# A change to a kernel

A Trainium2 kernel in Tile. Each change is traced through the code before it is run; then its result is given, and at the end why.

## The inputs

From the reference program:

~~~python
D_MODEL = 1024
BATCH = 1
SEQ = 256
DEPTH = 2
CHUNK = 64
Q_BLOCK = 128
EPS = 1e-6
GLA_HEADS = 4
GLA_DK = 64
GLA_DV = 128
GLA_RANK = 16
GLA_TAU = 16.0
DSA_HEADS = 4
DSA_HD = 128
IDX_HEADS = 8
IDX_HD = 64
TOPK_MAX = 256
DIFF_HEADS = 4
DIFF_HD = 64
BR_W = 512
N_BRANCH = 3
SIZES = [
    GLA_HEADS * GLA_DK, GLA_HEADS * GLA_DK, GLA_HEADS * GLA_DV, GLA_RANK, BR_W,
    DSA_HEADS * DSA_HD, DSA_HEADS * DSA_HD, DSA_HEADS * DSA_HD,
    IDX_HEADS * IDX_HD, IDX_HD, IDX_HEADS, BR_W,
    DIFF_HEADS * 2 * DIFF_HD, DIFF_HEADS * 2 * DIFF_HD, DIFF_HEADS * 2 * DIFF_HD, BR_W,
    N_BRANCH * D_MODEL,
]
N_IN = int(sum(SIZES))
SPLIT_AT = [int(s) for s in np.cumsum(SIZES)[:-1]]
kernel_name = "hybrid_gla_dsa_diff_chunk_causal"
F32 = jnp.float32
_drawn_inputs = setup_inputs
def setup_inputs(seed: int = 0) -> dict:
    key = jax.random.key(seed)
    ks = jax.random.split(key, 16)
    nrm = jax.random.normal
    L = DEPTH
    return {
        "x": nrm(ks[0], (BATCH, SEQ, D_MODEL), F32),
        "norm_g": 1.0 + 0.02 * nrm(ks[1], (L, D_MODEL), F32),
        "w_in": nrm(ks[2], (L, D_MODEL, N_IN), F32) * D_MODEL ** -0.5,
        "gla_wa2": nrm(ks[3], (L, GLA_RANK, GLA_HEADS * GLA_DK), F32) * GLA_RANK ** -0.5,
        "gla_ba": 1.0 + 0.1 * nrm(ks[4], (L, GLA_HEADS * GLA_DK), F32),
        "gla_norm_g": 1.0 + 0.02 * nrm(ks[5], (L, GLA_DV), F32),
        "dsa_qn_g": 1.0 + 0.02 * nrm(ks[6], (L, DSA_HD), F32),
        "dsa_kn_g": 1.0 + 0.02 * nrm(ks[7], (L, DSA_HD), F32),
        "diff_qn_g": 1.0 + 0.02 * nrm(ks[8], (L, DIFF_HD), F32),
        "diff_kn_g": 1.0 + 0.02 * nrm(ks[9], (L, DIFF_HD), F32),
        "diff_lq1": 0.1 * nrm(ks[10], (L, DIFF_HD), F32),
        "diff_lk1": 0.1 * nrm(ks[11], (L, DIFF_HD), F32),
        "diff_lq2": 0.1 * nrm(ks[12], (L, DIFF_HD), F32),
        "diff_lk2": 0.1 * nrm(ks[13], (L, DIFF_HD), F32),
        "w_br": nrm(ks[14], (L, N_BRANCH, BR_W, D_MODEL), F32) * BR_W ** -0.5,
        "w_out": nrm(ks[15], (L, D_MODEL, D_MODEL), F32) * D_MODEL ** -0.5,
    }
def setup_inputs(seed=0):
    import zlib
    import numpy as np
    out = dict(_drawn_inputs(seed))
    spreads = {}
    factors = {'gla_norm_g': 5.429,
     'dsa_qn_g': 8.0,
     'dsa_kn_g': 8.0,
     'diff_qn_g': 6.161,
     'diff_kn_g': 6.248,
     'diff_lq1': 3.288,
     'diff_lk1': 4.727,
     'diff_lq2': 8.0,
     'diff_lk2': 8.0}
    for name, (base, spread) in spreads.items():
        noise = np.random.default_rng([zlib.crc32(name.encode()), seed]).standard_normal(out[name].shape)
        drawn = base * np.exp(spread * noise) if base else spread * noise
        out[name] = __import__('jax').numpy.asarray(drawn.astype(out[name].dtype))
    for name, factor in factors.items():
        out[name] = (out[name] * factor).astype(out[name].dtype)
    return out
~~~

## The kernel

This version passes the check below.

~~~python
import math
from contextlib import ExitStack
import concourse.bass as bass
import concourse.tile as tile
from concourse import mybir
from concourse._compat import with_exitstack
F32 = mybir.dt.float32
F32R = mybir.dt.float32r
BF16 = mybir.dt.bfloat16
AF = mybir.ActivationFunctionType
OP = mybir.AluOpType
AX = mybir.AxisListType.X
PSUM = bass.MemoryType.PSUM
L, T, D, BR = 2, 256, 1024, 512
NB = 3
P = 128
NOSYNC = mybir.DependencyInfo(mybir.DependencyClass.NoSync, mybir.DependencyReason.DATA)
CH = 512
KD8 = D // P
EPS = 1e-6
SMALL = 104
TOPK = 64
HALVES = ((slice(0, 64), slice(64, 128)), (slice(64, 128), slice(0, 64)))
NEG = -1e30
MASKED = -3.0e38
TAKEN = -3.4028234e38
COL = dict(gq=0, gk=256, gv=512, ga=1024, gz=1040, bq=1552, bk=2064, bv=2576, iq=3088, ik=3600,
           iw=3664, bz=3672, cq=4184, ck=4696, cv=5208, cz=5720, gate=6232)
ORDER = ["bq", "cq", "ck", "gate2", "cz", "bk", "cv", "gq", "iq", "bv", "gv", "gz", "bz", "gate0", "gate3",
         "gate4", "br0", "gate5", "gate1", "br1", "out00", "out10", "out01", "out11"]
BRANCHES = (0, 2, 1)
UNIT, NUNIT = {}, 0
for _c in ORDER:
    UNIT[_c] = NUNIT
    NUNIT += 2 * NB if _c.startswith("br") else 2 if _c.startswith("out") else 4
def columns(*widths):
    at, res = 0, {}
    for name, w in widths:
        res[name] = (at, at + w)
        at += w
    return res, at
PK, NPK = columns(("ind", 2), ("qg", L), ("kg", L), ("dqg", L), ("dkg", L), ("glag", L * P))
PT, NPT = columns(("m0", P), ("m1", P), ("lam", L * 4 * 64))
HOLD = 3
MERGE_WAIT = 4
WARM = 10
AHEAD1 = 2
FIRST = 1
Y = dict(sm0=0, qk0=1, qk=3, dsa0=6, dec0=8, diff0=1, gla0=0, att0=3, top=1, blog=2, bpT=11, by=6, clog=4,
         cpT=2, cy=2, za=17, q2=5, st=27, go=9)
BUFS = dict(w2=6, kp=25, w4=6, ev=2, raw=5, wt=6, ahead=21)
@with_exitstack
def trunk(ctx: ExitStack, tc: tile.TileContext, x_in, units, wsmall, eye, pack, ptmp, wa2b, out):
    nc = tc.nc
    V, A, G, TE = nc.vector, nc.scalar, nc.gpsimd, nc.tensor
    cp = ctx.enter_context(tc.tile_pool(name="cp", bufs=1))
    wp = ctx.enter_context(tc.tile_pool(name="wp", bufs=1))
    sp = ctx.enter_context(tc.tile_pool(name="sp", bufs=1))
    pp = ctx.enter_context(tc.tile_pool(name="pp", bufs=4, space=PSUM))
    cnt = [0]
    def nm(s):
        cnt[0] += 1
        return f"{s}_{cnt[0]}"
    def w2(shape, dt=F32, n="w2"):
        return sp.tile(shape, dt, tag="w2", bufs=BUFS["w2"], name=nm(n))
    def ev(shape, dt=F32, n="ev"):
        return sp.tile(shape, dt, tag="ev", bufs=BUFS["ev"], name=nm(n))
    def kp(shape, dt=F32, n="kp"):
        return sp.tile(shape, dt, tag="kp", bufs=BUFS["kp"], name=nm(n))
    def w4(shape, dt=F32, n="w4"):
        return sp.tile(shape, dt, tag="w4", bufs=BUFS["w4"], name=nm(n))
    def tiny(w, n="t"):
        return sp.tile([P, w], F32, tag="tiny", bufs=24, name=nm(n))
    def pj(shape, n="pj"):
        return pp.tile(shape, F32, tag="pj", bufs=4, name=nm(n))
    def at(shape, n="at"):
        return pp.tile(shape, F32, tag="at", bufs=4, name=nm(n))
    x = cp.tile([P, 2, D], F32, name="x")
    HV = [slice(h * 512, h * 512 + 512) for h in range(2)]
    def xload(t):
        for h in HV:
            nc.sync.dma_start(x[:, t, h], x_in[t * P:(t + 1) * P, h])
    eyeg = cp.tile([P, P + L * KD8], F32, name="eyeg")
    ident, gT = eyeg[:, :P], eyeg[:, P:]
    half = cp.tile([P, 16], F32, name="half")
    warm = cp.tile([P, 16], F32, name="warm")
    pk = cp.tile([P, NPK], F32, name="pk")
    wah = cp.tile([P, L, 256], F32R, name="wah")
    wal = cp.tile([P, L, 256], F32R, name="wal")
    def pkc(name, a=0, b=None):
        s, e = PK[name]
        return pk[:, s + a:(e if b is None else s + b)]
    def ptc(pt, name, a=0, b=None):
        s, e = PT[name]
        return pt[:, s + a:(e if b is None else s + b)]
    class Stream:
        def __init__(self):
            self.made, self.splits, self.after = [], [], {}
        def hold(self, j, evac):
            if j < len(self.splits):
                for a, b in zip(self.splits[j], evac):
                    tc.add_manual_dep(a.ins, b.ins.name, NOSYNC, reason="order")
            else:
                self.after[j] = evac
        def need(self, i, ahead=None):
            ahead = BUFS["ahead"] if ahead is None else ahead
            while len(self.made) < min(L * NUNIT, i + 1 + ahead):
                j = len(self.made)
                raw = wp.tile([P, 1024], F32, tag="raw", bufs=BUFS["raw"], name=nm("raw"))
                nc.sync.dma_start(raw, units[j])
                hi = wp.tile([P, 1024], F32R, tag="whi", bufs=BUFS["wt"], name=nm("whi"))
                lo = wp.tile([P, 1024], F32R, tag="wlo", bufs=BUFS["wt"], name=nm("wlo"))
                self.splits.append((A.activation(hi, raw, AF.Copy), V.tensor_sub(lo, raw, hi.bitcast(F32))))
                if j in self.after:
                    self.hold(j, self.after[j])
                self.made.append((hi.rearrange("p (k n) -> p k n", k=2), lo.rearrange("p (k n) -> p k n", k=2)))
            return self.made[i]
    ws = Stream()
    class Flow:
        def __init__(self):
            self.tasks, self.done = [], set()
        def start(self, gen, wait, need=()):
            self.tasks.append([wait, set(need), gen])
        def pump(self):
            for task in list(self.tasks):
                if not task[1] <= self.done:
                    continue
                if task[0] > 0:
                    task[0] -= 1
                    continue
                try:
                    task[0] = next(task[2]) - 1
                except StopIteration:
                    self.tasks.remove(task)
        def until(self, marks):
            while not marks <= self.done:
                self.pump()
    flow = Flow()
    def mm3(ps, lh, ll, rh, rl, first, last):
        TE.matmul(ps, lh, rh, start=first, stop=False)
        TE.matmul(ps, lh, rl, start=False, stop=False)
        TE.matmul(ps, ll, rh, start=False, stop=last)
    def rstd(ss, n, dim):
        v, r = tiny(n, "v"), tiny(n, "r")
        G.tensor_scalar(v, ss, 1.0 / dim, EPS, op0=OP.mult, op1=OP.add)
        G.tensor_tensor(r, v, half[:, :n], op=OP.pow)
        return r
    def split(ps, shape, n, mk=None):
        mk = mk or w2
        hi, lo = mk(shape, F32R, n + "h"), mk(shape, F32R, n + "l")
        A.activation(hi, ps, AF.Copy)
        V.tensor_sub(lo, ps, hi.bitcast(F32))
        return hi, lo
    hTh = cp.tile([P, KD8, T], F32R, name="hTh")
    hTl = cp.tile([P, KD8, T], F32R, name="hTl")
    ss = [cp.tile([P, 2], F32, name=f"ss{t}") for t in range(2)]
    def sumsq(t, hf):
        junk = w2([P, 512], BF16, "junk")
        A.activation(junk, x[:, t, HV[hf]], AF.Square, scale=1.0 / math.sqrt(D), accum_out=ss[t][:, hf:hf + 1])
    def norm_in(l, t):
        v, r = tiny(1, "v"), tiny(1, "r")
        V.scalar_tensor_tensor(v, ss[t][:, 0:1], EPS, ss[t][:, 1:2], op0=OP.add, op1=OP.add)
        G.tensor_tensor(r, v, half[:, :1], op=OP.pow)
        tt = slice(t * P, t * P + P)
        for hf in range(2):
            h = w2([P, 512], F32, "h")
            V.tensor_scalar_mul(h, x[:, t, HV[hf]], r)
            ps = at([P, 4, P], "hps")
            for j in range(4):
                TE.transpose(ps[:, j], h[:, j * P:(j + 1) * P], ident)
            for j in range(4):
                k = 4 * hf + j
                g = gT[:, l * KD8 + k:l * KD8 + k + 1]
                e = (A.activation(hTh[:, k, tt], ps[:, j], AF.Copy, scale=g),
                     V.scalar_tensor_tensor(hTl[:, k, tt], ps[:, j], g, hTh[:, k, tt].bitcast(F32),
                                            op0=OP.mult, op1=OP.subtract))
        if t == 0:
            ws.hold(l * NUNIT + HOLD, e)
    def project(jobs):
        for ps, lhs, u, r, nk, ts in jobs:
            for i in r:
                wh, wl = ws.need(u + i)
                for kk in range(2):
                    k = 2 * i + kk
                    for t in ts:
                        mm3(ps[t], *lhs(k, t), wh[:, kk], wl[:, kk], k == 0, k == nk - 1)
                    flow.pump()
    def hT(k, t):
        return hTh[:, k, t * P:(t + 1) * P], hTl[:, k, t * P:(t + 1) * P]
    def accs(c):
        return [pj([P, CH], c) for _ in range(2)]
    def proj(c, base, nu=4, lhs=hT, u=None):
        ps = accs(c)
        project([(ps, lhs, base + UNIT[c] if u is None else u, range(nu), 2 * nu, (0, 1))])
        return ps
    def proj_first(base):
        p0, p1 = accs(ORDER[0]), accs(ORDER[1])
        u0, u1 = base + UNIT[ORDER[0]], base + UNIT[ORDER[1]]
        project([(p0, hT, u0, range(4), KD8, (0,)), (p1, hT, u1, range(AHEAD1), KD8, (0,)),
                 (p0, hT, u0, range(4), KD8, (1,))])
        yield p0
        project([(p1, hT, u1, range(AHEAD1), KD8, (1,)), (p1, hT, u1, range(AHEAD1, 4), KD8, (0, 1))])
        yield p1
    def headnorm(ps, nh, dh):
        sq = ev([P, CH], F32, "sq")
        A.activation(sq, ps, AF.Square)
        ss = tiny(nh, "ss")
        V.tensor_reduce(ss, sq.rearrange("p (h d) -> p h d", h=nh), axis=AX, op=OP.add)
        r = rstd(ss, nh, dh)
        n = ev([P, CH], F32, "qn")
        V.tensor_tensor(n.rearrange("p (h d) -> p h d", h=nh), ps.rearrange("p (h d) -> p h d", h=nh),
                        r.unsqueeze(2).to_broadcast([P, nh, dh]), op=OP.mult)
        return n
    def transposed(n):
        ps = at([P, 4, P], "qkT")
        for b in range(4):
            TE.transpose(ps[:, b], n[:, b * P:(b + 1) * P], ident)
        return ps
    def qkT(n, gain, hi, lo):
        ps = transposed(n)
        A.activation(hi, ps, AF.Copy, scale=gain)
        V.scalar_tensor_tensor(lo, ps, gain, hi.bitcast(F32), op0=OP.mult, op1=OP.subtract)
    def silu2(ps, n):
        th = ev([P, CH], F32, "th")
        A.activation(th, ps, AF.Tanh, scale=0.5)
        o = kp([P, CH], F32, n)
        V.scalar_tensor_tensor(o, th, 1.0, ps, op0=OP.add, op1=OP.mult)
        return o
    def yT(y):
        ps = at([P, 4, P], "yT")
        for b in range(4):
            TE.transpose(ps[:, b], y[:, b * P:(b + 1) * P], ident)
        return [[a[:, k] for k in range(4)] for a in split(ps, [P, 4, P], "yT", kp)]
    m01 = cp.tile([P, 2, P], F32R, name="m01")
    negi = cp.tile([P, P], BF16, name="negi")
    rowsb = cp.tile([P, P], BF16, name="rowsb")
    colsb = cp.tile([P, T], BF16, name="colsb")
    gains = cp.tile([P, 2 * L], F32, name="gains")
    nlam = cp.tile([P, L], F32, name="nlam")
    def constants():
        nc.sync.dma_start(pk, pack)
        pt = w4([P, NPT], F32, "pt")
        nc.sync.dma_start(pt, ptmp)
        wa = w2([P, L, 256], F32, "wa")
        nc.sync.dma_start(wa, wa2b)
        A.activation(wah, wa, AF.Copy)
        V.tensor_sub(wal, wa, wah.bitcast(F32))
        A.activation(m01[:, 0], ptc(pt, "m0"), AF.Copy)
        A.activation(m01[:, 1], ptc(pt, "m1"), AF.Copy)
        A.activation(negi, ident, AF.Copy, scale=NEG)
        G.memset(rowsb[:, :64], 1.0)
        G.memset(rowsb[:, 64:], 0.0)
        G.memset(colsb[:, :T - 64], 0.0)
        G.memset(colsb[:, T - 64:], NEG)
        V.tensor_scalar_mul(gains[:, :L], pkc("qg"), 1.0 / math.sqrt(128.0))
        V.tensor_scalar_mul(gains[:, L:], pkc("dqg"), 0.125)
        for l in range(L):
            li = 0.8 - 0.6 * math.exp(-0.3 * l)
            e = tiny(2, "lame")
            for i in range(2):
                pr = sp.tile([P, 64], F32, tag="lamp", bufs=2, name=nm("lamp"))
                s = tiny(1, "lams")
                V.tensor_mul(pr, ptc(pt, "lam", (l * 4 + 2 * i) * 64, (l * 4 + 2 * i + 1) * 64),
                             ptc(pt, "lam", (l * 4 + 2 * i + 1) * 64, (l * 4 + 2 * i + 2) * 64))
                V.tensor_reduce(s, pr, axis=AX, op=OP.add)
                A.activation(e[:, i:i + 1], s, AF.Exp)
            d = tiny(1, "lamd")
            V.tensor_sub(d, e[:, 1:2], e[:, 0:1])
            V.tensor_scalar_add(nlam[:, l:l + 1], d, -li)
    idle = w2([P, CH], BF16, "idle")
    V.memset(idle, 0.0)
    ps = pj([P, CH], "idle")
    for _ in range(WARM):
        TE.matmul(ps, idle[:, :P], idle, start=True, stop=True)
    G.memset(half, -0.5)
    A.activation(warm, half, AF.Tanh)
    xload(0)
    nc.sync.dma_start(eyeg, eye)
    for t in range(2):
        for h in range(2):
            sumsq(t, h)
        norm_in(0, t)
        if t == 0:
            ws.need(FIRST, 0)
            xload(1)
    for l in range(L):
        base = l * NUNIT
        li = 0.8 - 0.6 * math.exp(-0.3 * l)
        yTs = {}
        wsh = wp.tile([P, KD8 * SMALL], F32R, tag="wsh", bufs=1, name=nm("wsh"))
        wsl = wp.tile([P, KD8 * SMALL], F32R, tag="wsl", bufs=1, name=nm("wsl"))
        wsh3 = wsh.rearrange("p (k n) -> p k n", k=KD8)
        wsl3 = wsl.rearrange("p (k n) -> p k n", k=KD8)
        bqT = [(kp([P, 4, P], F32R, "bqh"), kp([P, 4, P], F32R, "bql")) for _ in range(2)]
        bkT = (w4([P, 4, T], F32R, "bkh"), w4([P, 4, T], F32R, "bkl"))
        tts = [slice(t * P, t * P + P) for t in range(2)]
        def cq_task(mark, ps, dst):
            n = headnorm(ps, 8, 64)
            yield Y["qk"]
            ps, gain = transposed(n), gains[:, L + l:L + l + 1]
            for c, (own, other) in enumerate(HALVES):
                A.activation(dst[c][own], ps[own], AF.Copy, scale=gain[own])
            for c, (own, other) in enumerate(HALVES):
                V.scalar_tensor_tensor(dst[c][other], ps[own], gain[own], dst[c][own].bitcast(F32),
                                       op0=OP.mult, op1=OP.subtract)
            flow.done.add(mark)
        def ck_task(mark, ps, tt):
            n = headnorm(ps, 8, 64)
            yield Y["qk"]
            ps, gain = transposed(n), pkc("dkg", l, l + 1)
            for c, (own, other) in enumerate(HALVES):
                A.activation(ckT[c][own, :, tt], ps[own], AF.Copy, scale=gain[own])
                V.scalar_tensor_tensor(ckT[2 + c][own, :, tt], ps[own], gain[own], ckT[c][own, :, tt].bitcast(F32),
                                       op0=OP.mult, op1=OP.subtract)
                A.activation(ckT[c][other, :, tt], ps[own], AF.Copy, scale=gain[own])
            flow.done.add(mark)
        def qk_task(mark, ps, nh, dh, gain, hi, lo):
            n = headnorm(ps, nh, dh)
            yield Y["qk"]
            qkT(n, gain, hi, lo)
            flow.done.add(mark)
        smT = (sp.tile([P, T], F32R, tag="smh", bufs=1, name=nm("smh")),
               sp.tile([P, T], F32R, tag="sml", bufs=1, name=nm("sml")))
        ikT = (sp.tile([P, T], F32R, tag="ikh", bufs=1, name=nm("ikh")),
               sp.tile([P, T], F32R, tag="ikl", bufs=1, name=nm("ikl")))
        iws = sp.tile([P, 2, 8], F32, tag="iws", bufs=2, name=nm("iws"))
        def load_small():
            wsr = w4([P, KD8 * SMALL], F32, "wsr")
            nc.sync.dma_start(wsr, wsmall[l])
            A.activation(wsh, wsr, AF.Copy)
            V.tensor_sub(wsl, wsr, wsh.bitcast(F32))
        def small_task():
            G.memset(smT[0][96:P].bitcast(F32), 1.0)
            G.memset(smT[1][96:P].bitcast(F32), 0.0)
            ps = at([SMALL, T], "small")
            for k in range(KD8):
                mm3(ps, wsh3[:, k], wsl3[:, k], hTh[:, k], hTl[:, k], k == 0, k == KD8 - 1)
            sm = w2([P, T], F32, "sm")
            A.activation(sm[:SMALL], ps, AF.Copy)
            A.activation(ikT[0][0:64], ps[0:64], AF.Copy)
            A.activation(ikT[0][64:P], ps[0:64], AF.Copy)
            V.tensor_sub(ikT[1][0:64], ps[0:64], ikT[0][0:64].bitcast(F32))
            A.activation(ikT[1][64:P], ikT[1][0:64].bitcast(F32), AF.Copy)
            A.activation(smT[0][:SMALL], ps, AF.Copy)
            V.tensor_sub(smT[1][:SMALL], ps, smT[0][:SMALL].bitcast(F32))
            yield 3
            tp = at([P, 2, SMALL], "iw")
            for t in range(2):
                TE.transpose(tp[:, t], sm[:SMALL, tts[t]], ident[:SMALL, :SMALL])
            V.tensor_scalar_mul(iws, tp[:, :, 96:104], 0.125 / math.sqrt(8.0))
            flow.done.add("iw")
        def project_T(c):
            for bp in range(2):
                ps = pj([P, 2, T], c)
                for j in range(2):
                    cb = slice((2 * bp + j) * P, (2 * bp + j + 1) * P)
                    for k in range(KD8):
                        wh, wl = ws.need(base + UNIT[c] + k // 2)
                        mm3(ps[:, j], wh[:, k % 2, cb], wl[:, k % 2, cb], hTh[:, k], hTl[:, k], k == 0, k == KD8 - 1)
                        if k % 4 == 3:
                            flow.pump()
                yield ps
        def split_iq(ps):
            even, odd = w2([P, 2, T], F32R, "iqe"), w2([P, 2, T], F32R, "iqo")
            A.activation(even[0:64], ps[0:64], AF.Copy)
            A.activation(odd[64:P], ps[64:P], AF.Copy)
            V.tensor_sub(even[64:P], ps[0:64], even[0:64].bitcast(F32))
            V.tensor_sub(odd[0:64], ps[64:P], odd[64:P].bitcast(F32))
            return even, odd
        def dsa_index(t):
            S = (t + 1) * P
            acc = sp.tile([P, T], F32, tag="acc", bufs=2, name=nm("acc"))
            first = True
            per = CH // S
            for half_ in range(2):
                for b0 in range(0, 4, per):
                    ps = at([P, per, S], "dots")
                    for j in range(per):
                        b = b0 + j
                        q = iqT[b // 2][half_]
                        TE.matmul(ps[:, j], q[:, b % 2, tts[t]], ikT[0][:, :S], start=True, stop=False)
                        TE.matmul(ps[:, j], q[:, b % 2, tts[t]], ikT[1][:, :S], start=False, stop=True)
                    rl = w2([P, per, S], F32, "relu")
                    A.activation(rl, ps, AF.Relu)
                    for j in range(per):
                        h = 2 * (b0 + j) + half_
                        w = iws[:, t, h:h + 1]
                        if first:
                            V.tensor_scalar(acc[:, :S], rl[:, j], w, 0.0, op0=OP.mult, op1=OP.add)
                        else:
                            V.scalar_tensor_tensor(acc[:, :S], rl[:, j], w, acc[:, :S], op0=OP.mult, op1=OP.add)
                        first = False
                    yield 1
            G.memset(acc[0:64, S - 64:S], MASKED)
            work = sp.tile([P, T], F32, tag="work", bufs=2, name=nm("work"))
            src = acc
            for r in range(TOPK // 8):
                m8 = tiny(8, "m8")
                V.max(m8, src[:, :S])
                V.match_replace(work[:, :S], m8, src[:, :S], TAKEN)
                src = work
                yield Y["top"]
            ns = sp.tile([P, T], BF16, tag="ns", bufs=2, name=nm("ns"))
            nf = sp.tile([P, T], BF16, tag="nf", bufs=1, name=nm("nf"))
            V.tensor_tensor(ns[:, :S], work[:, :S], acc[:, :S], op=OP.is_equal)
            V.tensor_scalar(nf[:, :S], acc[:, :S], 0.0, 0.0, op0=OP.mult, op1=OP.not_equal)
            V.tensor_max(ns[:, :S], ns[:, :S], nf[:, :S])
            G.memset(ns[0:64, S - 64:S], 1.0)
            notsel[t] = ns
        def softmax_rows(ps, j, S, p, negm, sums, i):
            A.activation(p, ps[:, j], AF.Exp, bias=negm[:, i:i + 1], accum_out=sums[:, i:i + 1])
        def av(pT, vs, t):
            o = at([P, 4, P], "av")
            for h in range(4):
                hs = slice(h * P, h * P + P)
                for s in range(t + 1):
                    mm3(o[:, h], *pT[h][s], vs[s][0][:, hs], vs[s][1][:, hs], s == 0, s == t)
            return o
        def transposed_probs(pt, h0, per, t, pT):
            ps = at([P, per, t + 1, P], "pT")
            for j in range(per):
                for s in range(t + 1):
                    TE.transpose(ps[:, j, s], pt[:, j, s * P:(s + 1) * P], ident)
            hi, lo = split(ps, [P, per, t + 1, P], "pT")
            for j in range(per):
                pT[h0 + j] = [(hi[:, j, s], lo[:, j, s]) for s in range(t + 1)]
        def dsa_attend(t):
            S = (t + 1) * P
            per = CH // S
            sums, negm = tiny(4, "sums"), tiny(4, "negm")
            pT, prob = {}, {}
            for h0 in range(0, 4, per):
                ps = at([P, per, S], "blog")
                TE.matmul(ps, negi, notsel[t][:, :S].unsqueeze(1).to_broadcast([P, per, S]), start=True, stop=False)
                for j in range(per):
                    mm3(ps[:, j], bqT[t][0][:, h0 + j], bqT[t][1][:, h0 + j], bkT[0][:, h0 + j, :S],
                        bkT[1][:, h0 + j, :S], False, j == per - 1)
                V.tensor_reduce(negm[:, h0:h0 + per], ps, axis=AX, op=OP.max, negate=True)
                prob[h0] = w2([P, per, S], F32, "bp")
                for j in range(per):
                    softmax_rows(ps, j, S, prob[h0][:, j], negm, sums, h0 + j)
                yield 1
            rs = tiny(4, "rs")
            V.reciprocal(rs, sums)
            for h in range(4):
                p = prob[h // per * per][:, h % per]
                V.tensor_scalar_mul(p, p, rs[:, h:h + 1])
            yield Y["blog"]
            for h0 in range(0, 4, per):
                ps = at([P, per, t + 1, P], "pT")
                for j in range(per):
                    for s in range(t + 1):
                        TE.transpose(ps[:, j, s], prob[h0][:, j, s * P:(s + 1) * P], ident)
                hh = slice(h0, h0 + per)
                for s in range(t + 1):
                    hi, lo = (a[:, hh, tts[t]] if s == 0 else a[:, hh] for a in bpT[s])
                    A.activation(hi, ps[:, :, s], AF.Copy)
                    V.tensor_sub(lo, ps[:, :, s], hi.bitcast(F32))
                yield 1
            flow.done.add(f"bp{t}")
        def dsa_out():
            his, los = [], []
            for hp in range(2):
                o = at([P, 2, T], "av")
                for j in range(2):
                    h = 2 * hp + j
                    hs = slice(h * P, h * P + P)
                    v = [(a[:, hs] for a in val["bv"][s]) for s in range(2)]
                    mm3(o[:, j], *v[0], *(a[:, h] for a in bpT[0]), True, False)
                    mm3(o[:, j, P:], *v[1], *(a[:, h] for a in bpT[1]), False, True)
                y = w2([P, CH], F32, "yb")
                V.scalar_tensor_tensor(y, o.rearrange("p j t -> p (j t)"), 0.5, val["bz"][hp], op0=OP.mult, op1=OP.mult)
                hi, lo = split(y, [P, CH], "yb", kp)
                his.append(hi.rearrange("p (j t) -> p j t", j=2))
                los.append(lo.rearrange("p (j t) -> p j t", j=2))
                yield 1
            for t in range(2):
                yTs[1, t] = [[a[h // 2][:, h % 2, tts[t]] for h in range(4)] for a in (his, los)]
                flow.done.add(f"y1{t}")
        def dsa_task():
            flow.start(dsa_out(), Y["by"], {"bp0", "bp1", "bv", "bz"})
            yield from dsa_index(0)
            flow.start(dsa_attend(0), Y["att0"], {"bq0", "bk0"})
            yield from dsa_index(1)
            flow.start(dsa_attend(1), Y["att0"], {"bq1", "bk0", "bk1"})
        def diff_task(t):
            S = (t + 1) * P
            per = CH // S
            sums, negm = tiny(8, "sums"), tiny(8, "negm")
            ratio, c1 = tiny(4, "ratio"), tiny(4, "c1")
            pT, prob = {}, {}
            for h0 in range(0, 4, per):
                for c in range(2):
                    i0 = c * 4 + h0
                    ps = at([P, per, S], "clog")
                    TE.matmul(ps, rowsb, colsb[:, T - S:].unsqueeze(1).to_broadcast([P, per, S]),
                              start=True, stop=False)
                    for j in range(per):
                        h = h0 + j
                        q = cqT[t][c]
                        TE.matmul(ps[:, j], q[:, h], ckT[c][:, h, :S], start=False, stop=False)
                        TE.matmul(ps[:, j], q[:, h], ckT[2 + c][:, h, :S], start=False, stop=j == per - 1)
                    V.tensor_reduce(negm[:, i0:i0 + per], ps, axis=AX, op=OP.max, negate=True)
                    p = w2([P, per, S], F32, "cp")
                    for j in range(per):
                        softmax_rows(ps, j, S, p[:, j], negm, sums, i0 + j)
                    prob[h0, c] = p
                    yield 1
                hh = slice(h0, h0 + per)
                r2 = tiny(4, "r2")
                V.reciprocal(r2[:, :per], sums[:, 4 + h0:4 + h0 + per])
                V.scalar_tensor_tensor(ratio[:, hh], r2[:, :per], nlam[:, l:l + 1], sums[:, hh],
                                       op0=OP.mult, op1=OP.mult)
                V.reciprocal(c1[:, hh], sums[:, hh])
                for j in range(per):
                    V.scalar_tensor_tensor(prob[h0, 0][:, j], prob[h0, 1][:, j], ratio[:, h0 + j:h0 + j + 1],
                                           prob[h0, 0][:, j], op0=OP.mult, op1=OP.add)
            yield Y["clog"]
            for h0 in range(0, 4, per):
                transposed_probs(prob[h0, 0], h0, per, t, pT)
                yield 1
            yield Y["cpT"]
            o = av(pT, val["cv"], t)
            ss = tiny(4, "ss")
            junk = w2([P, CH], F32, "junk")
            for h in range(4):
                A.activation(junk[:, h * P:(h + 1) * P], o[:, h], AF.Square, scale=c1[:, h:h + 1],
                             accum_out=ss[:, h:h + 1])
            r = rstd(ss, 4, 128)
            f = tiny(4, "f")
            V.scalar_tensor_tensor(f, r, 0.5 * (1.0 - li), c1, op0=OP.mult, op1=OP.mult)
            y = w2([P, CH], F32, "yc")
            for h in range(4):
                hs = slice(h * P, h * P + P)
                V.scalar_tensor_tensor(y[:, hs], o[:, h], f[:, h:h + 1], val["cz"][t][:, hs], op0=OP.mult, op1=OP.mult)
            yield Y["cy"]
            yTs[2, t] = yT(y)
            flow.done.add(f"y2{t}")
        Es, kd, q2T = [], [], []
        decay = tiny(4, "decay")
        def decay_task():
            za = at([P, 2, 256], "za")
            for t in range(2):
                mm3(za[:, t], smT[0][:, tts[t]], smT[1][:, tts[t]], wah[:, l], wal[:, l], True, True)
            ab = w2([P, 2, 256], F32, "ab")
            A.activation(ab, za, AF.Abs)
            A.activation(ab, ab, AF.Exp, scale=-1.0)
            A.activation(ab, ab, AF.Ln, bias=1.0)
            la = w2([P, 2, 256], F32, "la")
            V.scalar_tensor_tensor(la, za, 0.0, ab, op0=OP.min, op1=OP.subtract)
            lah, lal = split(la, [P, 2, 256], "la")
            yield Y["za"]
            dec = at([P, 4], "dec")
            for h in range(4):
                for c in range(2):
                    TE.matmul(dec[c * 64:c * 64 + 64, h:h + 1], la[:, 1, h * 64:h * 64 + 64],
                              pkc("ind", c, c + 1), start=True, stop=True)
            A.activation(decay, dec, AF.Exp, scale=1.0 / 16.0)
            for t in range(2):
                Dp = at([P, 2, 256], "D")
                for c in range(2):
                    TE.matmul(Dp[:, c], m01[:, c], lah[:, t], start=True, stop=False)
                    TE.matmul(Dp[:, c], m01[:, c], lal[:, t], start=False, stop=True)
                E = kp([P, 2, 256], F32, "E")
                G.memset(E[64:P, 0], 0.0)
                A.activation(E[0:64, 0], Dp[0:64, 0], AF.Exp, scale=1.0 / 16.0)
                A.activation(E[:, 1], Dp[:, 1], AF.Exp, scale=1.0 / 16.0)
                Es.append(E)
                yield 1
            flow.done.add("dec")
        def gqk_task(ps_):
            q2s = []
            for t, ps in enumerate(ps_):
                q2 = w2([P, 4, 2, 64], F32, "q2")
                G.memset(q2[0:64, :, 1], 0.0)
                G.memset(q2[64:P, :, 0], 0.0)
                A.activation(q2[0:64, :, 0], ps[0:64, 0:256].rearrange("p (h d) -> p h d", h=4), AF.Copy)
                A.activation(q2[64:P, :, 1], ps[64:P, 0:256].rearrange("p (h d) -> p h d", h=4), AF.Copy)
                kf = w2([P, 4, 2, 64], F32, "kf")
                for c in range(2):
                    V.tensor_mul(kf[:, :, c], ps[:, 256:512].rearrange("p (h d) -> p h d", h=4),
                                 Es[t][:, c].rearrange("p (h d) -> p h d", h=4))
                kd.append(split(kf, [P, 4, 2, 64], "kd", kp))
                q2s.append(q2)
            yield Y["q2"]
            for t in range(2):
                qps = at([P, 4, P], "q2T")
                for h in range(4):
                    TE.transpose(qps[:, h], q2s[t][:, h].rearrange("p c d -> p (c d)"), ident)
                q2T.append(split(qps, [P, 4, P], "q2T", kp))
                yield 1
            flow.done.add("gq")
        def gla_task():
            carry = None
            S, o = [], []
            for t in range(2):
                sps = at([P, 4, P], "state")
                for h in range(4):
                    lh = kd[t][0][:, h].rearrange("p c d -> p (c d)")
                    ll = kd[t][1][:, h].rearrange("p c d -> p (c d)")
                    hs = slice(h * P, h * P + P)
                    mm3(sps[:, h], lh, ll, val["gv"][t][0][:, hs], val["gv"][t][1][:, hs], True, True)
                if t == 0:
                    carry = w2([P, 4, P], F32, "carry")
                    A.activation(carry[0:64], sps[64:P], AF.Copy)
                    A.activation(carry[64:P], sps[64:P], AF.Copy)
                    S.append(split(sps, [P, 4, P], "S"))
                else:
                    sd = w2([P, 4, P], F32, "sd")
                    V.tensor_tensor(sd, carry, decay.unsqueeze(2).to_broadcast([P, 4, P]), op=OP.mult)
                    V.tensor_tensor(sd, sps, sd, op=OP.add)
                    S.append(split(sd, [P, 4, P], "S"))
                yield 1
            ys = []
            for t in range(2):
                yield 1
                o = at([P, 4, P], "go")
                for h in range(4):
                    mm3(o[:, h], q2T[t][0][:, h], q2T[t][1][:, h], S[t][0][:, h], S[t][1][:, h], True, True)
                ss = tiny(4, "ss")
                junk = w2([P, CH], F32, "junk")
                for h in range(4):
                    A.activation(junk[:, h * P:(h + 1) * P], o[:, h], AF.Square, scale=0.125, accum_out=ss[:, h:h + 1])
                r = rstd(ss, 4, 128)
                f = tiny(4, "f")
                V.tensor_scalar_mul(f, r, 0.125 * 0.5)
                y = w2([P, CH], F32, "ya")
                for h in range(4):
                    hs = slice(h * P, h * P + P)
                    V.scalar_tensor_tensor(y[:, hs], o[:, h], f[:, h:h + 1], val["gz"][t][:, hs], op0=OP.mult, op1=OP.mult)
                ys.append(y)
            for t in range(2):
                yield Y["go"]
                yTs[0, t] = yT(ys[t])
                flow.done.add(f"y0{t}")
        notsel, val, th, mT = {}, {}, {}, {}
        bpT = [[w4([P, 4, T], F32R, "bpT") for _ in range(2)], [w2([P, 4, P], F32R, "bpT") for _ in range(2)]]
        flow.done.clear()
        cqT = [[kp([P, 4, P], F32R, "cq") for _ in range(2)] for _ in range(2)]
        ckT = [w4([P, 4, T], F32R, "ck") for _ in range(4)]
        for c, (own, other) in enumerate(HALVES):
            G.memset(ckT[2 + c][other].bitcast(F32), 0.0)
        heads = {
            "bq": (4, 128, gains[:, l:l + 1], bqT),
            "bk": (4, 128, pkc("kg", l, l + 1), [[a[:, :, tt] for a in bkT] for tt in tts]),
        }
        def merge_task(n, m):
            for t in range(2):
                ps = at([P, 4, P], "mT")
                for k in range(4):
                    TE.transpose(ps[:, k], m[t][:, k * P:(k + 1) * P], ident)
                hi, lo = kp([P, 4, P], F32R, "mTh"), kp([P, 4, P], F32R, "mTl")
                A.activation(hi, ps, AF.Copy, scale=0.5)
                V.scalar_tensor_tensor(lo, ps, 0.5, hi.bitcast(F32), op0=OP.mult, op1=OP.subtract)
                mT[n, t] = (hi, lo)
                yield 1
        def branches(n):
            m = [kp([P, CH], F32, "m") for _ in range(2)]
            for i, b in enumerate(BRANCHES):
                flow.until({f"y{b}{t}" for t in range(2)})
                pb = proj(f"br{n}", base, 2, lambda k, t: (yTs[b, t][0][k], yTs[b, t][1][k]),
                          base + UNIT[f"br{n}"] + 2 * i)
                for t in range(2):
                    g = th.pop((2 * b + n, t))
                    if i == 0:
                        V.scalar_tensor_tensor(m[t], g, 1.0, pb[t], op0=OP.add, op1=OP.mult)
                    else:
                        V.scalar_tensor_tensor(g, g, 1.0, pb[t], op0=OP.add, op1=OP.mult)
                        V.tensor_add(m[t], m[t], g)
            flow.start(merge_task(n, m), MERGE_WAIT)
        flow.start(dsa_task(), Y["dsa0"], {"iq", "iw"})
        flow.start(decay_task(), Y["dec0"], {"iw"})
        for t in range(2):
            flow.start(diff_task(t), Y["diff0"], {"cq0", "cq1", "ck0", "ck1", "cv", "cz"})
        flow.start(gla_task(), Y["gla0"], {"gq", "gv", "gz"})
        firsts = proj_first(base)
        for c in ORDER:
            if c.startswith("out"):
                break
            if c.startswith("br"):
                branches(int(c[2]))
                continue
            if c == "bz":
                val[c] = [silu2(ps.rearrange("p j t -> p (j t)"), c) for ps in project_T(c)]
                flow.done.add(c)
                continue
            if c == "iq":
                iqT = [split_iq(ps) for ps in project_T(c)]
                flow.done.add(c)
                continue
            ps_ = next(firsts) if c in ORDER[:2] else proj(c, base)
            if c == "bq":
                load_small()
                if l == 0:
                    constants()
                flow.start(small_task(), Y["sm0"])
            if c in heads:
                nh, dh, gain, dst = heads[c]
                for t in range(2):
                    flow.start(qk_task(f"{c}{t}", ps_[t], nh, dh, gain, *dst[t]), Y["qk0"])
            elif c == "cq":
                for t in range(2):
                    flow.start(cq_task(f"{c}{t}", ps_[t], cqT[t]), Y["qk0"])
            elif c == "ck":
                for t in range(2):
                    flow.start(ck_task(f"{c}{t}", ps_[t], tts[t]), Y["qk0"])
            elif c == "gq":
                flow.start(gqk_task(ps_), 0, {"dec"})
            elif c.startswith("gate"):
                for t in range(2):
                    th[int(c[4]), t] = kp([P, CH], F32, "gate")
                    A.activation(th[int(c[4]), t], ps_[t], AF.Tanh, scale=0.5)
            elif c[1] == "v":
                val[c] = [split(ps, [P, CH], c, kp) for ps in ps_]
                flow.done.add(c)
            else:
                val[c] = [silu2(ps, c) for ps in ps_]
                if c == "gz":
                    for g in val[c]:
                        g3 = g.rearrange("p (h d) -> p h d", h=4)
                        G.tensor_tensor(g3, g3, pkc("glag", l * P, l * P + P).unsqueeze(1).to_broadcast([P, 4, P]),
                                        op=OP.mult)
                flow.done.add(c)
        po = {(n, t): pj([P, CH], "out") for n in range(2) for t in range(2)}
        po_end = at([P, 256], "out") if l + 1 == L else None
        for h, n, t in ((0, 0, 0), (0, 0, 1), (0, 1, 0), (0, 1, 1), (1, 0, 0), (1, 1, 0), (1, 0, 1), (1, 1, 1)):
            cols = [(po[n, t], slice(0, CH))]
            if (l, n, t) == (L - 1, 1, 1):
                cols = [(po[n, t][:, :256], slice(0, 256)), (po_end, slice(256, CH))]
            for ps, c in cols:
                for k in range(4):
                    wh, wl = ws.need(base + UNIT[f"out{n}{h}"] + k // 2)
                    hi, lo = mT[h, t]
                    mm3(ps, hi[:, k], lo[:, k], wh[:, k % 2, c], wl[:, k % 2, c],
                        h == 0 and k == 0, h == 1 and k == 3)
                    if k % 2:
                        flow.pump()
                if h == 0:
                    continue
                xc = x[:, t, n * CH + c.start:n * CH + c.stop]
                V.tensor_add(xc, ps, xc)
                if l + 1 == L:
                    nc.sync.dma_start(out[t * P:(t + 1) * P, n * CH + c.start:n * CH + c.stop], xc)
                else:
                    sumsq(t, n)
                    if n == 1:
                        norm_in(l + 1, t)
def _lay_out(inputs):
    import numpy as np
    g = {k: np.asarray(v) for k, v in inputs.items()}
    w_in, w_br, w_out = g["w_in"], g["w_br"], g["w_out"]
    f = w_in.dtype
    def unit(w):
        n, m = w.shape
        return w.reshape(2, P, m).transpose(1, 0, 2).reshape(P, 2 * m)
    units = np.empty((L * NUNIT, P, 1024), f)
    small = np.empty((L, P, KD8 * SMALL), f)
    i = 0
    for l in range(L):
        for name in ORDER:
            n = int(name[-1]) if name[-1].isdigit() else 0
            if name.startswith("br"):
                parts = [w_br[l, b, h * 256:h * 256 + 256, n * CH:n * CH + CH] for b in BRANCHES for h in range(2)]
            elif name.startswith("out"):
                n, h0 = int(name[3]), 512 * int(name[4])
                parts = [w_out[l, h0 + h * 256:h0 + h * 256 + 256, n * CH:n * CH + CH] for h in range(2)]
            else:
                c = COL["gate"] + CH * n if name.startswith("gate") else COL[name]
                parts = [w_in[l, h * 256:h * 256 + 256, c:c + CH] for h in range(4)]
            for p in parts:
                units[i] = unit(p)
                i += 1
        s = np.concatenate([w_in[l, :, COL["ik"]:COL["ik"] + 64], w_in[l, :, COL["ga"]:COL["ga"] + 16],
                            np.zeros((D, 16), f), w_in[l, :, COL["iw"]:COL["iw"] + 8]], axis=1)
        small[l] = s.reshape(KD8, P, SMALL).transpose(1, 0, 2).reshape(P, KD8 * SMALL)
    pack, ptmp = np.zeros((P, NPK), f), np.zeros((P, NPT), f)
    def put(name, a):
        dst, (s, e) = (pack, PK[name]) if name in PK else (ptmp, PT[name])
        dst[:, s:e] = a
    r = np.arange(P)
    put("m0", ((r[None, :] < r[:, None]) & (r[:, None] < 64)).astype(f))
    put("m1", (r[None, :] < r[:, None]).astype(f))
    put("ind", np.stack([(r < 64), r >= 0], axis=1).astype(f))
    put("qg", g["dsa_qn_g"].T)
    put("kg", g["dsa_kn_g"].T)
    put("dqg", np.concatenate([g["diff_qn_g"].T] * 2, axis=0))
    put("dkg", np.concatenate([g["diff_kn_g"].T] * 2, axis=0))
    put("glag", np.broadcast_to(g["gla_norm_g"].reshape(1, L * P), (P, L * P)))
    lam = np.stack([g["diff_lq1"], g["diff_lk1"], g["diff_lq2"], g["diff_lk2"]], axis=1)
    put("lam", np.broadcast_to(lam.reshape(1, L * 4 * 64), (P, L * 4 * 64)))
    eye = np.concatenate([np.eye(P, dtype=f), g["norm_g"].reshape(L * KD8, P).T], axis=1)
    wa2b = np.zeros((P, L, 256), f)
    wa2b[64:80] = g["gla_wa2"].transpose(1, 0, 2)
    wa2b[SMALL] = g["gla_ba"]
    return {"x": g["x"].reshape(T, D), "units": units, "wsmall": small, "eye": eye, "pack": pack, "ptmp": ptmp,
            "wa2b": np.ascontiguousarray(wa2b)}
def kernel(**inputs):
    import numpy as np
    import concourse.bacc as bacc
    from concourse.bass_utils import run_bass_kernel_spmd as run
    nc = bacc.Bacc("TRN2", target_bir_lowering=False, num_devices=1)
    arrays, args = {}, []
    for name, a in _lay_out(inputs).items():
        a = np.ascontiguousarray(a)
        arrays[f"in_{name}"] = a
        args.append(nc.dram_tensor(f"in_{name}", a.shape, mybir.dt.from_np(a.dtype), kind="ExternalInput").ap())
    out = nc.dram_tensor("out", (T, D), F32, kind="ExternalOutput").ap()
    with tile.TileContext(nc, schedule_with_timeline_sim=True) as tc:
        trunk(tc, *args, out)
    r = run(nc, [arrays], core_ids=[0])
    return r.results[0]["out"].reshape(1, T, D)
~~~

## The check

Each version is built for the chip and then run in the instruction-level simulator with its race detector on. The run must end, and the outputs must be finite and agree with the reference within bounds. A version can fail by a data race, a semaphore race, a deadlock, NaN or inf, wrong values, a read of memory that it has not written, or a refusal by the build. The simulator fills memory that was never written with NaN and refuses most reads of bytes that still belong to an earlier tile. Tile gives a tile its slot at its first write; tiles of one tag take their slots in the order in which the code first writes them, while other ready work may be reordered; a deadlock over slots is found when the kernel is built.

## Change 1, to the kernel above

~~~diff
--- before.py
+++ after.py
@@ -48,7 +48,7 @@
 FIRST = 1
 Y = dict(sm0=0, qk0=1, qk=3, dsa0=6, dec0=8, diff0=1, gla0=0, att0=3, top=1, blog=2, bpT=11, by=6, clog=4,
          cpT=2, cy=2, za=17, q2=5, st=27, go=9)
-BUFS = dict(w2=6, kp=25, w4=6, ev=2, raw=5, wt=6, ahead=21)
+BUFS = dict(w2=6, kp=20, pair=9, w4=6, ev=2, raw=4, wt=5, ahead=21)
 @with_exitstack
 def trunk(ctx: ExitStack, tc: tile.TileContext, x_in, units, wsmall, eye, pack, ptmp, wa2b, out):
     nc = tc.nc
@@ -75,6 +75,10 @@
         return pp.tile(shape, F32, tag="pj", bufs=4, name=nm(n))
     def at(shape, n="at"):
         return pp.tile(shape, F32, tag="at", bufs=4, name=nm(n))
+    half = cp.tile([P, 16], F32, name="half")
+    warm = cp.tile([P, 16], F32, name="warm")
+    hTh = cp.tile([P, KD8, T], F32R, name="hTh")
+    hTl = cp.tile([P, KD8, T], F32R, name="hTl")
     x = cp.tile([P, 2, D], F32, name="x")
     HV = [slice(h * 512, h * 512 + 512) for h in range(2)]
     def xload(t):
@@ -82,8 +86,6 @@
             nc.sync.dma_start(x[:, t, h], x_in[t * P:(t + 1) * P, h])
     eyeg = cp.tile([P, P + L * KD8], F32, name="eyeg")
     ident, gT = eyeg[:, :P], eyeg[:, P:]
-    half = cp.tile([P, 16], F32, name="half")
-    warm = cp.tile([P, 16], F32, name="warm")
     pk = cp.tile([P, NPK], F32, name="pk")
     wah = cp.tile([P, L, 256], F32R, name="wah")
     wal = cp.tile([P, L, 256], F32R, name="wal")
@@ -140,6 +142,21 @@
         TE.matmul(ps, lh, rh, start=first, stop=False)
         TE.matmul(ps, lh, rl, start=False, stop=False)
         TE.matmul(ps, ll, rh, start=False, stop=last)
+    def mm2(ps, lh, ll, r, first, last):
+        TE.matmul(ps, lh, r, start=first, stop=last)
+        TE.matmul(ps[:, 0], ll, r[:, 0], start=False, stop=last)
+    def both(ps, o):
+        for i, p in enumerate(ps):
+            A.activation(o[:, 2 * i:2 * i + 2], p[:, :, 1], AF.Copy)
+            V.tensor_tensor(o[:, 2 * i:2 * i + 2], p[:, :, 0], o[:, 2 * i:2 * i + 2], op=OP.add)
+        return o
+    def pair(shape, n):
+        return sp.tile([P, 2] + shape, F32R, tag="pair", bufs=BUFS["pair"], name=nm(n))
+    def split2(ps, shape, n):
+        t = pair(shape, n)
+        A.activation(t[:, 0], ps, AF.Copy)
+        V.tensor_sub(t[:, 1], ps, t[:, 0].bitcast(F32))
+        return t
     def rstd(ss, n, dim):
         v, r = tiny(n, "v"), tiny(n, "r")
         G.tensor_scalar(v, ss, 1.0 / dim, EPS, op0=OP.mult, op1=OP.add)
@@ -151,8 +168,6 @@
         A.activation(hi, ps, AF.Copy)
         V.tensor_sub(lo, ps, hi.bitcast(F32))
         return hi, lo
-    hTh = cp.tile([P, KD8, T], F32R, name="hTh")
-    hTl = cp.tile([P, KD8, T], F32R, name="hTl")
     ss = [cp.tile([P, 2], F32, name=f"ss{t}") for t in range(2)]
     def sumsq(t, hf):
         junk = w2([P, 512], BF16, "junk")
@@ -410,12 +425,11 @@
         def softmax_rows(ps, j, S, p, negm, sums, i):
             A.activation(p, ps[:, j], AF.Exp, bias=negm[:, i:i + 1], accum_out=sums[:, i:i + 1])
         def av(pT, vs, t):
-            o = at([P, 4, P], "av")
+            ps = [at([P, 2, 2, P], "av") for _ in range(2)]
             for h in range(4):
-                hs = slice(h * P, h * P + P)
                 for s in range(t + 1):
-                    mm3(o[:, h], *pT[h][s], vs[s][0][:, hs], vs[s][1][:, hs], s == 0, s == t)
-            return o
+                    mm2(ps[h // 2][:, h % 2], *pT[h][s], vs[s][:, :, h * P:h * P + P], s == 0, s == t)
+            return both(ps, w2([P, 4, P], F32, "o"))
         def transposed_probs(pt, h0, per, t, pT):
             ps = at([P, per, t + 1, P], "pT")
             for j in range(per):
@@ -594,29 +608,30 @@
             carry = None
             S, o = [], []
             for t in range(2):
-                sps = at([P, 4, P], "state")
+                ps = [at([P, 2, 2, P], "state") for _ in range(2)]
                 for h in range(4):
                     lh = kd[t][0][:, h].rearrange("p c d -> p (c d)")
                     ll = kd[t][1][:, h].rearrange("p c d -> p (c d)")
-                    hs = slice(h * P, h * P + P)
-                    mm3(sps[:, h], lh, ll, val["gv"][t][0][:, hs], val["gv"][t][1][:, hs], True, True)
+                    mm2(ps[h // 2][:, h % 2], lh, ll, val["gv"][t][:, :, h * P:h * P + P], True, True)
+                sps = both(ps, w2([P, 4, P], F32, "state"))
                 if t == 0:
                     carry = w2([P, 4, P], F32, "carry")
                     A.activation(carry[0:64], sps[64:P], AF.Copy)
                     A.activation(carry[64:P], sps[64:P], AF.Copy)
-                    S.append(split(sps, [P, 4, P], "S"))
+                    S.append(split2(sps, [4, P], "S"))
                 else:
                     sd = w2([P, 4, P], F32, "sd")
                     V.tensor_tensor(sd, carry, decay.unsqueeze(2).to_broadcast([P, 4, P]), op=OP.mult)
                     V.tensor_tensor(sd, sps, sd, op=OP.add)
-                    S.append(split(sd, [P, 4, P], "S"))
+                    S.append(split2(sd, [4, P], "S"))
                 yield 1
             ys = []
             for t in range(2):
                 yield 1
-                o = at([P, 4, P], "go")
+                ps = [at([P, 2, 2, P], "go") for _ in range(2)]
                 for h in range(4):
-                    mm3(o[:, h], q2T[t][0][:, h], q2T[t][1][:, h], S[t][0][:, h], S[t][1][:, h], True, True)
+                    mm2(ps[h // 2][:, h % 2], q2T[t][0][:, h], q2T[t][1][:, h], S[t][:, :, h], True, True)
+                o = both(ps, w2([P, 4, P], F32, "o"))
                 ss = tiny(4, "ss")
                 junk = w2([P, CH], F32, "junk")
                 for h in range(4):
@@ -711,7 +726,7 @@
                     th[int(c[4]), t] = kp([P, CH], F32, "gate")
                     A.activation(th[int(c[4]), t], ps_[t], AF.Tanh, scale=0.5)
             elif c[1] == "v":
-                val[c] = [split(ps, [P, CH], c, kp) for ps in ps_]
+                val[c] = [split(ps, [P, CH], c, kp) if c == "bv" else split2(ps, [CH], c) for ps in ps_]
                 flow.done.add(c)
             else:
                 val[c] = [silu2(ps, c) for ps in ps_]
@@ -798,7 +813,7 @@
     import numpy as np
     import concourse.bacc as bacc
     from concourse.bass_utils import run_bass_kernel_spmd as run
-    nc = bacc.Bacc("TRN2", target_bir_lowering=False, num_devices=1)
+    nc = bacc.Bacc("TRN2", target_bir_lowering=False, num_devices=1, dynamic_dma_scratch_size=256)
     arrays, args = {}, []
     for name, a in _lay_out(inputs).items():
         a = np.ascontiguousarray(a)
~~~

### Trace

1. Hunks in order.
 - `BUFS`: `kp` 25→20, new tag `pair` with 9 slots, `raw` 5→4, `wt` 6→5.
 - `half`, `warm`, `hTh`, `hTl` are declared earlier in pool `cp`.
 - New helpers `mm2`, `both`, `pair`, `split2`.
 - `av` takes two `at` PSUM tiles `[P, 2, 2, P]` and returns a `w2` tile.
 - `gla_task`: state and output go through `mm2`/`both`; `S` moves from `w2` to `pair`.
 - `cv` and `gv` move from `kp` to `pair`; `bv` stays in `kp`.
 - `dynamic_dma_scratch_size=256`.

2. Moved declarations. `G.memset(half, -0.5)` still precedes `A.activation(warm, half, AF.Tanh)`, and `hTh`/`hTl` are still written in `norm_in` before any projection. Only addresses change.

3. Space, in bytes per partition. Tag tiles:
 - `w2` 6·2048 = 12288, `w4` 6·4096 = 24576, `ev` 4096, `kp` 20·2048 = 40960.
 - `pair` 9·4096 = 36864, `raw` 16384, `whi`+`wlo` 40960.
 - `wsh`+`wsl` 6656, `tiny` 768, `smh/sml/ikh/ikl` 4096, `iws` 128.
 - `acc`+`work` 4096, `ns`+`nf` 1536, `lamp` 512. Subtotal 193920.
 - `cp`: 8192+576+128+1088+4096+16384+64+1024+256+256+512+64 = 32640.

 The total is 226560. The Trainium skill's SBUF page gives 224 KiB active, 229376; less 256 that leaves about 229,000, so about 2,400 are spare. The old total, 212224, fits under about 212,800 by the same count, which supports it. Every DMA is `nc.sync`, so no software descriptor ring is used here.

4. Does `mm2` keep its sums? Each `at` tile is 512 fp32, one bank. For h=0 the `start` matmul clears the bank's bits and writes columns 0–255; the second adds to 0–127. For h=1 `start` clears bits, not data, and writes 256–511; h=0 is complete by then. In `av` at t=1 both s trips of one h finish before the next h. Column block 0 holds lh·vh + ll·vh and block 1 holds lh·vl; `both` adds them, which is the old three-term product. The first matmul has `stop=last` before its companion; the PSUM page says `last_mm` has no observable effect. The values hold.

5. Operand legality. In `both` the vector add has one PSUM input, `p[:, :, 0]`, and one SBUF input, `o`. `carry[0:64]` from `sps[64:P]` is a single-input scalar copy. `sd = sps + sd` has both inputs starting at partition 0. `S[t][:, :, h]` is `[P, 2, P]`, fully written by `split2`. Nothing is read unwritten.

6. Does `pair` with 9 slots suffice? A layer makes cv 2, gv 2, S 2, six tiles. Layer 1's fourth tile waits for layer 0's `cv`, last read in a task that finishes before `br0` ends. That closes.

7. Can the new `w2` tile `o` lock against `at`? In `diff_task(1)` four `pT` tiles are held when `av` begins, but the matmuls need only two `at` slots and release all four before `o` is required. `at` tiles are emptied before each yield, so two are available. `S` leaving `w2` takes four tiles out of the old load.

8. Does `kp` with 20 slots suffice? Pumps are counted from the yield of `bq`; each full projection gives 8. So `cq` ends at 8, `cv` 48, `gq` 56, `iq` 64, `bv` 72, `gv` 80, `gz` 88, `bz` 96, `gate0` 104, `gate3` 112, `gate4` 120, then `br0`.
 - Middle: at 72 the holders are `bqT` 4, `gate2` 2, `kd` 4, `q2T` 4, y2 4 = 18. `bv` wants 4, so the third waits. `dsa_attend(0)` reads `bqT[0]` for the last time without needing a `kp` slot, which frees two. This one resolves.
 - `gz` then waits for `kd`, whose state matmuls need only `at` slots. It resolves too.

9. The same count at `br0`, layer 0. `gla_task` runs from 89 and makes its `yT` at 102 and 111. `dsa_index(0)` starts at 71, `dsa_attend(1)` starts running at 97 and marks `bp1` at 103, and `dsa_out` runs at 110 and 111. So before the first write of `m` at about pump 124 these `kp` tiles are live:
 - y0: `yT` makes hi and lo for two t, 4 tiles. y2: likewise 4. y1: `split(y, [P, CH], "yb", kp)` twice, 4.
 - gates: `th[int(c[4]), t] = kp(...)` for gate2, gate0, gate3, gate4, 8 tiles.

 By then `bv`, `bz`, `gz`, `kd`, `q2T`, `bqT`, `cz` have had their last readers. The live set is 20, exactly every slot.

10. Who can free one for `m[0]`? Its first write is `V.scalar_tensor_tensor(m[t], g, 1.0, pb[t], ...)`.
 - gate0 is `g` in that very instruction, so it is released only after `m[0]` has a slot.
 - gate4 and gate2 (n=0, b=2 and b=1) are last read by `V.tensor_add(m[t], m[t], g)`, which needs `m`.
 - gate3 is used in `br1`.
 - All y tiles are read again in `br1` through `yTs[b, t]`.

11. Can reordering bring `br1` forward? PSUM tag `pj` has 4 slots, first written in code order. The two tiles of `br0`, i=0, stay held, since only the blocked writes of `m` read them. The pairs of i=1 and i=2 can empty in place through `g, g`. The next pair, `gate5`, is evacuated only into `kp` tiles that follow `m` in that tag, so it keeps the other two slots. `gate1` and then `br1` get no `pj` slot; no y tile is released. The circle is closed: `m` needs y or a gate, y needs `br1`, `br1` needs `gate5`'s banks, `gate5` needs `kp` behind `m`.

12. Check against the passing constant: with 25 slots the same place needs 22, so it fits. Moving `cv` and `gv` out of `kp` frees nothing here, because their readers finished earlier.

13. Weighing: space, PSUM bits, operands and `pair` close. The `kp` circle follows from tile lifetimes and tag order rather than timing, so it should be met on every schedule, during the build. The forecast is a slot deadlock at `br0` of layer 0.

Verdict before the run: it deadlocks (chance of passing: 5 in 100).

### Result

The version deadlocked.

~~~text
DeadlockException: Deadlock detected!
Tile m_603_2606 (needed by I-2646, InstTensorScalarPtr from kernel.py::681) is waiting for a slot of tag 'kp' of pool 'sp' (bufs=20); all of that tag's slots are held by gate_223_848, gate_224_850, gate_558_2399, gate_559_2401, gate_585_2524, gate_586_2526, gate_601_2602, gate_602_2604, yTh_370_1504, yTh_388_1607, yTh_552_2368, yTh_579_2495, yTl_371_1505, yTl_389_1608, yTl_553_2369, yTl_580_2496, ybh_573_2474, ybh_583_2514, ybl_574_2475, ybl_584_2515.
Tile gate1_651_2828 (needed by I-2836, InstMatmult from kernel.py::142) is waiting for a slot of tag 'pj' of pool 'pp' (bufs=4); all of that tag's slots are held by br0_605_2608, br0_606_2609, gate5_629_2732, gate5_630_2733.
Tile whi_569_2443 (needed by I-2445, InstActivation from kernel.py::115) is waiting for a slot of tag 'whi' of pool 'wp' (bufs=5); all of that tag's slots are held by whi_544_2314, whi_548_2338, whi_556_2383, whi_563_2407, whi_566_2425.
Tile raw_595_2566 (needed by I-2567, InstDMACopy from kernel.py::112) is waiting for a slot of tag 'raw' of pool 'wp' (bufs=4); all of that tag's slots are held by raw_568_2441, raw_575_2478, raw_589_2530, raw_592_2548.
If the tiles on a line above must be live at the same time, raise bufs= for their tag or give some of them another tag.
  line 823, in kernel: with tile.TileContext(nc, schedule_with_timeline_sim=True) as tc:
~~~

## Trying a fix

Steps 9 to 11 found it: the 8 gate, 8 yTh/yTl and 4 ybh/ybl tiles hold all 20 `kp` slots before `m_603`, while `br0_605/606` and `gate5_629/630` hold `pj`. Two more slots are needed; `pair` uses six tiles a layer and can give one up.

~~~diff
--- before.py
+++ after.py
@@ -49,5 +49,5 @@
 Y = dict(sm0=0, qk0=1, qk=3, dsa0=6, dec0=8, diff0=1, gla0=0, att0=3, top=1, blog=2, bpT=11, by=6, clog=4,
          cpT=2, cy=2, za=17, q2=5, st=27, go=9)
-BUFS = dict(w2=6, kp=20, pair=9, w4=6, ev=2, raw=4, wt=5, ahead=21)
+BUFS = dict(w2=6, kp=22, pair=8, w4=6, ev=2, raw=4, wt=5, ahead=21)
 @with_exitstack
 def trunk(ctx: ExitStack, tc: tile.TileContext, x_in, units, wsmall, eye, pack, ptmp, wa2b, out):
~~~

Both `m` tiles fit beside the 20 holders. `gate1` also reaches 22: y 12, gate3 2, `mT` 4, gate5 2, gate1 2; `br1` writes `m` after y0 is released. Two `kp` slots cost the 4096 bytes that one `pair` slot returns, so the total stays 226560. With 8, layer 1's third `pair` tile waits for layer 0's finished `cv`. The remaining risk is a hidden fault in layer 1 or in the space count. Chance of passing: 84 in 100.

The patched version stopped with an error in the simulator.

~~~text
RuntimeError: I-1430: start=False matmul into av_354_1427 outside an open accumulation group in that PSUM bank (none started, already stopped, or the data belongs to another group): missing start=True?
~~~

### A second try, on top of the first

The first fault is gone: the build ended and the simulator reached I-1430, where a fault that the deadlock hid now shows. `av_354_1427` is the first `at` tile of `av`, three numbers earlier. In `diff_task(0)`, t=0, so `s == 0` and `s == t` both hold. `mm2` issues its wide matmul with `start=True, stop=True`, which opens and closes the group, then the companion into `ps[:, 0]` with `start=False`. Change 1 added that first `stop=last`; step 4 passed it by `last_mm` having no effect on the chip, but the check follows groups. This repair leaves the group open until its last matmul, as `mm3` does. Mending `mm2` itself covers `av`, the state and the output alike, and av's last s at t=1. In `dsa_out` a group started over `o[:, j]` likewise stops on `o[:, j, P:]` alone.

~~~diff
--- before.py
+++ after.py
@@ -144,5 +144,5 @@
         TE.matmul(ps, ll, rh, start=False, stop=last)
     def mm2(ps, lh, ll, r, first, last):
-        TE.matmul(ps, lh, r, start=first, stop=last)
+        TE.matmul(ps, lh, r, start=first, stop=False)
         TE.matmul(ps[:, 0], ll, r[:, 0], start=False, stop=last)
     def both(ps, o):
~~~

Every `mm2` group now opens on the wide matmul and stops on its companion, before the next h starts in that bank. Its stop names only 128 of the 256 columns, but `dsa_out` already does this in the passing kernel, then starts the next j. Sums, tiles and space are unchanged. What could remain is an unrun fault after this point, in `both`, `split2` or layer 1; their operands and shapes agree on reading. Chance of passing: 92 in 100.

The patched version passed the check.

The run confirms both patches together; the patched version was not run on a chip. The `kp` edit cures the deadlock and gives up one `pair` slot of the change. The `stop=False` edit only quiets the check: `last_mm` has no observable effect on trn2, so the matmuls do the same as before. "Two more slots are needed" is too strong for `br0`: one serves `m[0]`, whose write frees a gate0 tile for `m[1]`.

## Why change 1 failed

The rule comes from the code and the message: tiles of one tag take slots in the order of their first writes, so a tag needs a slot for a tile whose own first write must run before any holder can be released. `kp=20` leaves none for `m[0]`; in the earlier passing kernel `kp=25` protected the same lines.

The second rule comes from the simulator's message: for plain matmuls such as those of `mm2` and `mm3` here, one with `start=False` must fall inside an accumulation group still open in its PSUM bank. The Trainium skill's PSUM page says that `last_mm` changes nothing on the chip, so the sums of `mm2` were right there and only the check saw the early stop. Before the change `mm3`, which keeps the stop for its third matmul, protected these lines.

The trace in hindsight. Steps 9 to 11 decided the first result.

Step 12 is false in "the same place needs 22". It needs 21: the write of `m[0]` frees gate0's first tile, which serves `m[1]`.

The byte total of step 3, recounted, is 226560, and the patched version keeps it: two `kp` slots more and one `pair` slot less. The pump counts of steps 8 and 9 recount correctly, and the first result shows no earlier `kp` deadlock at `bv`.

Step 4 holds for the sums, and the patched version passes with them. It weighed `stop=last` by the chip alone, while the simulator follows open groups, so the forecast missed a second failure behind the deadlock.

To carry over. When a change lowers `bufs` of a shared tag, count the tiles live at each first write of that tag and ask which of them can be released without that write. Follow the circle through the PSUM tag whose evacuation also needs the lowered tag, and credit an operand that the blocked write itself frees only to the next tile. Put `stop` on the last matmul of a group, even where the chip ignores it.
